# A change to a kernel

A Trainium2 kernel in Tile for eight cores. Each change is traced through the code before it is run; then its result is given, and at the end why.

## The inputs

From the reference program:

~~~python
D_MODEL = 1024
BATCH = 1
SEQ = 128
DEPTH = 2
DEC_BATCH = 1
DEC_SEQ = 256
PAST_LEN = 128
GRID_W = 64
HEAD_DIM = 64
D_ATT = D_MODEL // 2
D_CMLP = D_MODEL // 4
D_CONV = D_MODEL - D_ATT - D_CMLP
D_MIX = D_ATT + D_CMLP + D_CONV
H_ATT = D_ATT // HEAD_DIM
H_CMLP = D_CMLP // HEAD_DIM
CHUNK = 128
CONV_W = 3
NA_KH = 8
NA_KW = 16
NA_QB = 16
NA_KB = 32
D_IN = 3 * D_ATT + 2 * D_CMLP + 3 * D_CONV
D_FF = 2816
N_EXPERTS = 8
TOP_K = 2
N_MOD = 6
EPS = 1e-6
NEG_INF = -1e30
N_DENSE = (DEPTH + 1) // 2
N_MOE = DEPTH // 2
kernel_name = "hybrid_natten_gmlp_shortconv_dit_step"
_drawn_inputs = setup_float32
def setup_float32(seed: int = 0) -> dict:
    key = jax.random.key(0)
    ks = jax.random.split(key, 24)
    nrm = lambda k, shape, s: jax.random.normal(k, shape, jnp.float32) * s
    cache_shape = (DEC_BATCH, DEPTH, PAST_LEN, H_ATT, HEAD_DIM)
    return {
        'x_prompt': nrm(ks[0], (BATCH, SEQ, D_MODEL), 1.0),
        'x_sample': nrm(ks[1], (DEC_BATCH, DEC_SEQ, D_MODEL), 1.0),
        'cache_k': nrm(ks[2], cache_shape, 1.0),
        'cache_v': nrm(ks[3], cache_shape, 1.0),
        'c': nrm(ks[4], (DEC_BATCH, D_MODEL), 1.0),
        'c_ctx': nrm(ks[5], (D_MODEL,), 1.0),
        'w_ada': nrm(ks[6], (DEPTH, D_MODEL, N_MOD * D_MODEL), 0.5 * D_MODEL ** -0.5),
        'b_ada': nrm(ks[7], (DEPTH, N_MOD * D_MODEL), 0.01),
        'norm_g': 1.0 + nrm(ks[8], (DEPTH, 4, D_MODEL), 0.01),
        'w_in': nrm(ks[9], (DEPTH, D_MODEL, D_IN), D_MODEL ** -0.5),
        'w_out': nrm(ks[10], (DEPTH, D_MIX, D_MODEL), D_MIX ** -0.5),
        'rpb': nrm(ks[11], (DEPTH, H_ATT, 2 * NA_KH - 1, 2 * NA_KW - 1), 0.1),
        'g_v': 1.0 + nrm(ks[12], (DEPTH, D_CMLP), 0.01),
        'w_s': nrm(ks[13], (DEPTH, H_CMLP, CHUNK, CHUNK), CHUNK ** -0.5),
        'b_s': 1.0 + nrm(ks[14], (DEPTH, H_CMLP, CHUNK), 0.01),
        'w_conv': nrm(ks[15], (DEPTH, D_CONV, CONV_W), CONV_W ** -0.5),
        'w_ffn_gu': nrm(ks[16], (N_DENSE, D_MODEL, 2 * D_FF), D_MODEL ** -0.5),
        'w_ffn_d': nrm(ks[17], (N_DENSE, D_FF, D_MODEL), D_FF ** -0.5),
        'w_router': nrm(ks[18], (N_MOE, D_MODEL, N_EXPERTS), D_MODEL ** -0.5),
        'w_moe_gu': nrm(ks[19], (N_MOE, N_EXPERTS, D_MODEL, 2 * D_FF), D_MODEL ** -0.5),
        'w_moe_d': nrm(ks[20], (N_MOE, N_EXPERTS, D_FF, D_MODEL), D_FF ** -0.5),
    }
def setup_float32(seed=0):
    import zlib
    import numpy as np
    out = dict(_drawn_inputs(seed))
    spreads = {}
    factors = {'rpb': 200.0,
     'g_v': 141.561,
     'b_s': 200.0,
     'cache_k': 8.0,
     'cache_v': 5.527,
     'norm_g': 2.875}
    for name, (base, spread) in spreads.items():
        noise = np.random.default_rng([zlib.crc32(name.encode()), seed]).standard_normal(out[name].shape)
        drawn = base * np.exp(spread * noise) if base else spread * noise
        out[name] = __import__('jax').numpy.asarray(drawn.astype(out[name].dtype))
    for name, factor in factors.items():
        out[name] = (out[name] * factor).astype(out[name].dtype)
    return out
def setup_inputs():
    return {k: jnp.asarray(v).astype(jnp.bfloat16) for k, v in setup_float32(0).items()}
~~~

## The kernel

This version passes the check below. Parts that the changes do not touch are left out, as marked.

~~~python
import numpy as np
import ml_dtypes
import concourse.bass as bass
from concourse import mybir
BF = mybir.dt.bfloat16
F32 = mybir.dt.float32
I32 = mybir.dt.int32
ALU = mybir.AluOpType
AF = mybir.ActivationFunctionType
AX = mybir.AxisListType
GROUPS = [list(range(8))]
ALL = ("core_a", "core_b", "hbm")
PAIR = ("core_a", "core_b")
EPS = 1e-6
def input_shard_spec():
    return {
        "cache_k": (None, None, None, ALL, None),
        "cache_v": (None, None, None, ALL, None),
        "c": (None, ALL),
        "c_ctx": (ALL,),
        "w_ada": (None, ALL, None),
        "rpb": (None, ALL, None, None),
# ... lines 23 to 28 left out
def _window_mask():
    c = np.arange(64)
    start = np.clip(c - 8, 0, 48)
    valid = (c[None, :] >= start[:, None]) & (c[None, :] < start[:, None] + 16)
    m = np.where(valid, 0.0, -1e30).astype(np.float32)
    return np.tile(m, (2, 4)).astype(ml_dtypes.bfloat16)
def kernel(tc, ins, outs):
    nc = tc.nc
    V, S, G, T, SP = nc.vector, nc.scalar, nc.gpsimd, nc.tensor, nc.sync
    W = 384
    SYNC = mybir.DependencyInfo(mybir.DependencyClass.Sync, mybir.DependencyReason.DATA)
# ... lines 40 to 42 left out
    iota_d = nc.inline_tensor(np.tile(np.arange(1, W + 1), (128, 1)).astype(np.float16))
    tab_d = nc.inline_tensor(np.concatenate([np.eye(8), np.tile(7 - np.arange(8), (8, 1)), np.tile(np.arange(8), (8, 1))], 1).astype(np.float32))
    scr = [nc.dram_tensor(f"toep{l}", [64, 7, 128], BF) for l in range(2)]
# ... lines 46 to 52 left out
    ):
        psp = [psum_main]
        def ps(shape, dt=F32):
            n = int(np.prod(shape[1:]))
            full = psp[0].tile([128, 512 if dt == F32 else 1024], dt, name="ps", tag="ps")
            v = full[: shape[0], :n]
            if len(shape) == 3:
                v = v.rearrange("p (a b) -> p a b", a=shape[1])
            elif len(shape) == 4:
                v = v.rearrange("p (a b c) -> p a b c", a=shape[1], b=shape[2])
            return v
        def kt(shape, dt, name, tag=None):
            return keep.tile(shape, dt, name=name, tag=tag or name)
        hall = kt([128, 8, 8, 48], BF, "hall")
        rows = kt([128, 3, 1024], BF, "rows")
        grecv = kt([128, 3, 9], BF, "grecv")
        frecv = kt([128, 8, 384], BF, "frecv")
        orecv = kt([128, 8, 48], BF, "orecv")
        m0r = kt([128, 8, 32], F32, "m0r")
        m1r = kt([128, 8, 64], F32, "m1r")
        m2r = kt([128, 8, 96], F32, "m2r")
        ssr = [kt([128, 8, 3], F32, f"ssr{l}") for l in range(2)]
        kvr = [kt([128, 8, 128], BF, f"kvr{l}") for l in range(2)]
        shared = [hall, rows, grecv, frecv, orecv, m0r, m1r, m2r, *ssr, *kvr]
        dmy = kt([128, 2], F32, "dmy")
        V.memset(dmy[:], 1.0)
        wide = kt([128, 512], BF, "wide")
        V.memset(wide[:], 1.0)
        ones = wide[:, 0:128]
        onem = kt([128, 128], BF, "onem")
        V.memset(onem[:], 1.0 / 1024)
        zrow = kt([1, 128], BF, "zrow")
        V.memset(zrow[:], 0.0)
        epst = kt([128, 1], F32, "epst")
        V.memset(epst[:], EPS)
        mhalf = kt([128, 3], F32, "mhalf")
# ... lines 89 to 93 left out
        def table(func):
            S.activation(dmy[:, 1:2], dmy[:, 0:1], func)
        craw = kt([128, 2], BF, "craw")
        S.dma_start(out=craw[:, 0:1], in_=ins["c_ctx"][:].rearrange("(p o) -> p o", o=1))
        table(AF.Silu)
        wada = {}
        def load_ada(l, j):
            t = ring.tile([128, 2048], BF, name="w", tag="w")
            d = SP.dma_start(out=t[:], in_=ins["w_ada"][l, :, j * 2048:(j + 1) * 2048])
            wada[l, j] = t
            return d
        load_ada(0, 0)
        SP.dma_start(out=craw[:, 1:2], in_=ins["c"][0, :].rearrange("(p o) -> p o", o=1))
        csil = kt([128, 2], F32, "csil")
        S.activation(csil[:], craw[:], AF.Silu)
        table(AF.Abs_reciprocal_sqrt)
        ident = kt([128, 128], BF, "ident")
        stg1 = kt([96, 128], BF, "stg1", tag="stg1")
        xr = kt([128, 3, 1024], BF, "xr", tag="b0")
        SP.dma_start(out=xr[:, 0, :], in_=ins["x_prompt"][0])
        for t in range(2):
            SP.dma_start(out=xr[:, 1 + t, :], in_=ins["x_sample"][0, 128 * t:128 * t + 128, :])
        stg2 = kt([64, 128], BF, "stg2")
        SP.dma_start(out=ident[:], in_=ident_d[:, :])
        SP.dma_start(out=stg1[:], in_=ins["b_ada"][:, :].rearrange("l (n p) -> (l n) p", p=128))
        SP.dma_start(out=stg2[:], in_=ins["norm_g"][:, :, :].rearrange("l f (n p) -> (l f n) p", p=128))
# ... lines 120 to 122 left out
        def after(dma, send):
            tc.add_manual_dep(dma.ins, send, SYNC, reason="keep the DMA engines free for the exchange")
        def load_win(l, dep, mid=lambda: None):
            t = tmp.tile([128, 8, 352], BF, name="win", tag="win", bufs=1)
# ... lines 127 to 129 left out
            for i, (src, n, dst) in enumerate(offs):
                d = SP.dma_start(out=t[:, :, dst:dst + n],
                                 in_=w[l, :, bass.ds(pid * n + src, n)].rearrange("(k p) c -> p k c", p=128))
                if i == 0 and dep:
                    after(d, dep)
                if i == 4:
                    mid()
            return t
        def load_wout(l, dep=None, js=(0, 1, 2, 3)):
            ts = []
            w = ins["w_out"]
            for j in js:
                t = ring.tile([128, 2, 1024], BF, name="w", tag="w")
                d = SP.dma_start(out=t[0:64], in_=w[l, 128 * j:128 * j + 128, :].rearrange("(r p) n -> p r n", p=64))
                if j == js[0] and dep:
                    after(d, dep)
                SP.dma_start(out=t[64:96], in_=w[l, 512 + 64 * j:512 + 64 * j + 64, :].rearrange("(r p) n -> p r n", p=32))
                SP.dma_start(out=t[96:128], in_=w[l, 768 + 64 * j:768 + 64 * j + 64, :].rearrange("(r p) n -> p r n", p=32))
                ts.append(t)
            return ts
        moe_w = []
        am1w = kt([128, 2, 8, 256], BF, "am1w", tag="am1")
        ex_id = [pid]
        NF = (12, 10)
        def moe_tile(j):
            if j < 2:
                return am1w[:, j]
            if j == 12:
                return kt([128, 2, 1024], BF, "wx", tag="fs")
            if j == 13:
                return hall[:].rearrange("p a b c -> p (a b c)")[:, 0:2048].rearrange("p (k c) -> p k c", k=2)
            if j == 14:
                ahead.append(ring.tile([128, 8, 256], BF, name="w", tag="w"))
            if j == 18:
                return ahead[0]
            return ring.tile([128, 8, 256] if is_up(j) else [128, 2, 1024], BF, name="w", tag="w")
        def is_up(j):
            return j < 12 or 18 <= j < 28
        ahead = []
        moe_h = [0]
        def load_moe(n, dep=None):
            gu, wd = ins["w_moe_gu"], ins["w_moe_d"]
            for i in range(n):
                j, h = moe_h[0] // 2, moe_h[0] % 2
                moe_h[0] += 1
                if h == 0:
                    moe_w.append(moe_tile(j))
                t = moe_w[j]
                e, i2 = j // 18, j % 18
                if is_up(j):
                    c = e * 1536 + (i2 // 2) * 256 + (i2 % 2) * 2816
                    d = SP.dma_start(out=t[:, 4 * h:4 * h + 4, :],
                                     in_=gu[0, bass.ds(ex_id[e], 1), 512 * h:512 * h + 512, c:c + 256].rearrange("e (k p) c -> p (e k) c", p=128))
                else:
                    r = e * 1536 + (i2 - NF[e]) * 256 + 128 * h
                    d = SP.dma_start(out=t[:, h, :], in_=wd[0, bass.ds(ex_id[e], 1), r:r + 128, :].rearrange("e p n -> p (e n)"))
                if i == 0 and dep:
                    after(d, dep)
        def w_up(e, f):
            b, h = e * 18 + f // 2 * 2, (f % 2) * 128
            return moe_w[b][:, :, h:h + 128], moe_w[b + 1][:, :, h:h + 128]
        def w_down(e, f):
            return moe_w[e * 18 + NF[e] + f // 2][:, f % 2, :]
# ... lines 193 to 208 left out
        xo = kt([48, 1024], BF, "xo", tag="rsend")
        def load_toep(l, eng=SP):
            for h in range(2):
                for t in range(2):
                    src = bass.AP(scr[l], (3 - 2 * t - h) * 128 + 63, [[7 * 128 - 1, 64], [128, 4], [1, 64]])
                    eng.dma_start(out=toep2[h * 64:h * 64 + 64, l, t, :].rearrange("p (a b) -> p a b", a=4), in_=src)
        def mask_toep(l):
            G.tensor_tensor(toep2[:, l], toep2[:, l], mask[:].unsqueeze(1).broadcast_to([128, 2, 256]), ALU.add)
        def load_params_a():
            for l in range(2):
                SP.dma_start(out=scr[l][:, :, :], in_=pad[:, l])
            SP.dma_start(out=ckr[:], in_=ins["cache_k"][0, :, :, 0, :].rearrange("l t d -> t l d"))
            SP.dma_start(out=mask[:], in_=mask_d[:, :])
        def load_params_b():
            load_toep(0)
            load_ada(0, 1)
            SP.dma_start(out=wcv[:], in_=ins["w_conv"][:, :, :].rearrange("l c j -> c l j"))
            SP.dma_start(out=wsr[:], in_=ins["w_s"][:, 0].rearrange("l p q -> p l q"))
            SP.dma_start(out=gvb2[:], in_=ins["g_v"][:, :].unsqueeze(0).broadcast_to([128, 2, 32]))
            load_ada(0, 2)
            SP.dma_start(out=cv2[:], in_=ins["cache_v"][0, :, :, 0, :].rearrange("l t d -> t l d"))
            for l in range(2):
                SP.dma_start(out=bsr2[:, l, :].rearrange("p (c q) -> p c q", c=3), in_=ins["b_s"][l, 0:1, :].unsqueeze(1).broadcast_to([1, 3, 128]))
            SP.dma_start(out=xo[0:16, :], in_=ins["x_prompt"][0, bass.ds(pid * 16, 16), :])
            SP.dma_start(out=xo[16:48, :], in_=ins["x_sample"][0, bass.ds(pid * 32, 32), :])
        def load_moe_params():
            SP.dma_start(out=tri[:], in_=tri_d[:, :])
            SP.dma_start(out=iot[:], in_=iota_d[:, :])
            SP.dma_start(out=own[:], in_=tab_d[bass.ds(pid, 1), :].broadcast_to([128, 24]))
            SP.dma_start(out=wrr[:], in_=ins["w_router"][0].rearrange("(k p) e -> p k e", p=128))
        def warm(n):
            p = ps([128, 512])
            for _ in range(n):
                T.matmul(p, lhsT=ones, rhs=wide[:], start=True, stop=True)
        with tc.collective(replica_groups=GROUPS, shared_outs=[b[:] for b in shared], sems=28) as cc:
            semi = iter(range(28))
            def send(dst, src, pat, kind="repeat"):
                sem = cc.sems[next(semi)]
                inc = cc.remote_dma_broadcast_einops(dst, src, remote_sem=sem, **{kind: pat})
                cc.wait_inc(sem, inc, acquire=[dst])
                return cc.last_trigger.ins.name
            warm(8)
# ... lines 251 to 254 left out
            def ada_part(l, j, msend, off):
                p = ps([128, 16, 4])
                w = wada[l, j]
                for n in range(16):
                    T.matmul(p[:, n, :], lhsT=w[:, n * 128:(n + 1) * 128], rhs=chl[:], start=True, stop=True)
                return V.tensor_reduce(msend[:, off:off + 32].rearrange("p (n s) -> p n s", s=2),
                                p.rearrange("p n (h s) -> p n s h", h=2), AX.X, ALU.add)
            def ada_sum(l, i0, i1, recv):
                n = (i1 - i0) * 16
                mv = mod[l][:, i0:i1].rearrange("p i d s -> p (i d s)")
                V.tensor_reduce(mv, recv[:].rearrange("p r f -> p f r"), AX.X, ALU.add)
                bv = bT[:, l * 48 + i0 * 8:l * 48 + i1 * 8]
                V.tensor_tensor(mod[l][:, i0:i1].rearrange("p i d s -> p (i d) s"),
                                mod[l][:, i0:i1].rearrange("p i d s -> p (i d) s"),
                                bv.unsqueeze(2).broadcast_to([128, n // 2, 2]), ALU.add)
# ... lines 270 to 291 left out
            def root_recip(out, mean, scale=1.0):
                S.activation(out, mean, AF.Abs_reciprocal_sqrt, bias=epst[:mean.shape[0]], scale=scale)
            def rsqrt_mean(out, in_, scale, n):
                t = tmp.tile([128, 3], F32, name="rsm", tag="rsm")
                V.tensor_scalar(t[:in_.shape[0], :n], in_, scale, EPS, ALU.mult, ALU.add)
                G.tensor_tensor(out, t[:in_.shape[0], :n], mhalf[:in_.shape[0], :n], ALU.pow)
# ... lines 298 to 302 left out
            def gb(l, f):
                return gT[:, l, f, :].unsqueeze(2).broadcast_to([128, 8, 2])
# ... lines 305 to 332 left out
            def trans_k(l):
                p = ps([64, 128], BF)
                T.transpose(p, ckr[:, l, :], ident[:])
                V.tensor_copy(kcT[l][:], p)
            def trans_w(l):
                p = ps([128, 128], BF)
                T.transpose(p, wsr[:, l, :], ident[:])
                V.tensor_copy(wsT[l][:], p)
            def conv_diag(l):
                for j in range(3):
                    V.tensor_scalar(dw[l][:, j, :], ident[0:32, 0:32], wcf[:, l, j:j + 1], None, ALU.mult)
            def mix_params(l):
                V.scalar_tensor_tensor(Af[l][:], mod[l][:, 4], 1.0, gb(l, 2), ALU.add, ALU.mult)
                V.tensor_tensor(Gm[l][:], mod[l][:, 2], gb(l, 1), ALU.mult)
                V.tensor_tensor(Gf[l][:], mod[l][:, 5], gb(l, 3), ALU.mult)
            def split(fn):
                for s, a, b in ((0, 0, 16), (1, 16, 48)):
                    last = fn(s, slice(a, b))
                return last
            def mulvec(out, in_, vec):
                split(lambda s, c: V.tensor_tensor(out[:, :, c], in_[:, :, c], vec[:, :, s:s + 1].broadcast_to([128, 8, c.stop - c.start]), ALU.mult))
            def sum_sq(src):
                sq = tmp.tile([128, 8, 48], BF, name="sq", tag="sq", bufs=1)
                S.activation(sq[:], src, AF.Square)
                return sq
            def rms_col(sq):
                pc = ps([48, 1])
                for k in range(8):
                    T.matmul(pc, lhsT=sq[:, k, :], rhs=onem[:, 0:1], start=k == 0, stop=k == 7)
                r = tmp.tile([48, 1], F32, name="rr", tag="rr")
                root_recip(r[:], pc)
                return r
            def rms_wide(sq):
                pr = ps([128, 48])
                for k in range(8):
                    T.matmul(pr, lhsT=onem[:], rhs=sq[:, k, :], start=k == 0, stop=k == 7)
                r = tmp.tile([128, 48], F32, name="rw", tag="rw")
                S.activation(r[:], pr, AF.Abs_reciprocal_sqrt, bias=epst[:])
                return lambda n=8: r[:].unsqueeze(1).broadcast_to([128, n, 48])
            def gated(out, sq, pieces, vec, done=lambda k0, k1: None):
                for emit, k0, k1 in pieces:
                    y = emit(k0, k1)
                    S.activation(sq[:, k0:k1], y, AF.Square)
                    split(lambda s, c: V.tensor_tensor(out[:, k0:k1, c], y[:, :, c],
                                                       vec[:, k0:k1, s:s + 1].broadcast_to([128, k1 - k0, c.stop - c.start]), ALU.mult))
                    done(k0, k1)
            def residual(pieces, Gvec):
                sq = tmp.tile([128, 8, 48], BF, name="sq", tag="sq", bufs=1)
                yg = tmp.tile([128, 8, 48], F32, name="e0", tag="e0")
                gated(yg, sq, pieces, Gvec)
                warm(1)
                r = rms_wide(sq)
                warm(4)
                V.tensor_tensor(yg[:], yg[:], r(), ALU.mult)
                V.tensor_tensor(xT[:], xT[:], yg[:], ALU.add)
            def spread(dst, vec):
                for s_, a, b in ((0, 0, 16), (1, 16, 48)):
                    G.tensor_copy(dst[:, :, a:b], vec[:, :, s_:s_ + 1].broadcast_to([128, 8, b - a]))
            def prenorm(Avec, shx, out, nwarm):
                sq = sum_sq(xT[:])
                warm(1)
                xa = tmp.tile([128, 8, 48], F32, name="e0", tag="e0")
# ... lines 395 to 403 left out
            def blk(ap, off, n):
                return ap[:, off:off + n].rearrange("p (r t) -> p r t", r=8)
            nat = ((0, 16, 0, 128, 1), (16, 48, 128, 256, 131))
            def mixer(l, h, win, wo, hooks):
# ... lines 408 to 427 left out
                vmT = tmp.tile([32, 384], F32, name="vmT", tag="vmT", bufs=1)
                V.tensor_copy(vmT[:], pV[64:96])
                uG = tmp.tile([32, 384], F32, name="uG", tag="uG", bufs=1)
# ... lines 431 to 439 left out
                kT = tmp.tile([64, 384], BF, name="kT", tag="kT", bufs=1)
                qT = tmp.tile([64, 384], BF, name="qT", tag="qT", bufs=1)
                gvm = tmp.tile([128, 3, 32], F32, name="gvm", tag="gvm")
                sqv = tmp.tile([128, 3, 32], F32, name="sqv", tag="sqv")
# ... lines 444 to 449 left out
                vT = tmp.tile([64, 384], BF, name="vT", tag="vT", bufs=1)
                S.copy(vT[:], pV[0:64])
                table(AF.Exp)
                send(ssr[l][:], sv[:], "R p f -> S p R f")
                hooks["ssr"](es.ins.name)
                if l == 0:
                    V.tensor_copy(wcf[:], wcv[:])
# ... lines 457 to 459 left out
                for t in range(2):
                    T.matmul(pSs[t][:, 0:256], lhsT=ident[:], rhs=toep[l][t], start=True, stop=False)
                for t in range(2):
                    q = qT[:, 128 + 128 * t:256 + 128 * t]
                    pS = pSs[t]
                    T.matmul(pS[:, 0:256], lhsT=q, rhs=kT[:, 128:384], start=False, stop=True)
                    T.matmul(pS[:, 256:384], lhsT=q, rhs=kcT[l][:], start=True, stop=True)
                pS = ps([128, 128])
                T.matmul(pS, lhsT=qT[:, 0:128], rhs=kT[:, 0:128], start=True, stop=True)
                pR = ps([128, 3, 64], BF)
                for t in range(3):
                    T.transpose(pR[:, t, :], vT[:, t * 128:(t + 1) * 128], ident[0:64, 0:64])
                vr = tmp.tile([128, 3, 64], BF, name="vr", tag="vr", bufs=1)
                for t in range(2):
                    jobs.append((pSs[t], 3, [vr[:, 1, :], vr[:, 2, :], cv[l]], 128 + 128 * t))
                jobs.append((pS, 1, [vr[:, 0, :]], 0))
                cgs = tmp.tile([32, 384], F32, name="cgs", tag="cgs", bufs=1)
                V.tensor_copy(cgs[:], pB[32:64])
                warm(2)
                P, sm, rs, dg, nm, PT = [], [], [], [], [], []
                rv = tmp.tile([128, 3], F32, name="rv", tag="rv")
                gvg = tmp.tile([128, 3, 32], F32, name="gvg", tag="gvg")
                for i, (pS, nk, vals, off) in enumerate(jobs):
                    nm.append(tmp.tile([128, 1], F32, name="nm", tag=f"nm{i}"))
                    V.tensor_reduce(nm[i][:], pS, AX.X, ALU.max, negate=True)
                    P.append(tmp.tile([128, nk * 128], BF, name="P", tag=f"P{i}", bufs=1))
                    sm.append(tmp.tile([128, 1], F32, name="sm", tag=f"sm{i}"))
                    rs.append(tmp.tile([128, 1], F32, name="rs", tag=f"rs{i}"))
                    dg.append(tmp.tile([128, 128], BF, name="dg", tag=f"dg{i}", bufs=1))
                    PT.append(tmp.tile([128, nk, 128], BF, name="PT", tag=f"PT{i}", bufs=1))
                    S.activation(P[i][:], pS, AF.Exp, bias=nm[i][:], accum_out=sm[i][:])
                    if i == 0:
                        st = tmp.tile([128, 3], F32, name="st", tag="st")
                        V.tensor_reduce(st[:], ssr[l][:].rearrange("p r f -> p f r"), AX.X, ALU.add)
                        rsqrt_mean(rv[:], st[:], 1.0 / 256, 3)
                        V.tensor_tensor(gvg[:], gvm[:], gvb[l].unsqueeze(1).broadcast_to([128, 3, 32]), ALU.mult)
                vmf = tmp.tile([128, 3, 32], F32, name="vmf", tag="vmf")
                vmh = tmp.tile([128, 3, 32], BF, name="vmh", tag="vmh")
                vml = tmp.tile([128, 3, 32], BF, name="vml", tag="vml")
                rvb = rv[:].unsqueeze(2).broadcast_to([128, 3, 32])
                G.tensor_tensor(vmf[:], gvg[:], rvb, ALU.mult)
                def norm(i):
                    V.reciprocal(rs[i][:], sm[i][:])
                    V.tensor_scalar(dg[i][:], ident[:], rs[i][:], None, ALU.mult)
                pPs = {}
                def p_t(i):
                    nk = jobs[i][1]
                    pPs[i] = ps([128, nk, 128])
                    for j in range(nk):
                        T.matmul(pPs[i][:, j, :], lhsT=P[i][:, j * 128:(j + 1) * 128], rhs=dg[i][:], start=True, stop=True)
                def p_v(i):
                    pS, nk, vals, off = jobs[i]
                    for j in range(nk):
                        T.matmul(pO[:, off:off + 128], lhsT=vals[j], rhs=PT[i][:, j, :], start=j == 0, stop=j == nk - 1)
                pM = ps([32, 384])
                T.matmul(pM, lhsT=ones[0:1, 0:32], rhs=bsr[l], start=True, stop=False)
                V.tensor_copy(vr[:], pR)
                norm(0)
                norm(1)
# ... lines 519 to 525 left out
                p_t(0)
                S.copy(PT[0][:], pPs[0])
                p_t(1)
                V.tensor_copy(PT[1][:], pPs[1])
                p_t(2)
                S.copy(PT[2][:], pPs[2])
                V.tensor_tensor(vml[:], vmf[:], vmh[:], ALU.subtract)
                bgs = tmp.tile([32, 384], F32, name="bgs", tag="bgs", bufs=1)
                S.copy(bgs[:], pB[0:32])
                warm(1)
                for t in range(3):
# ... lines 537 to 543 left out
                oT = tmp.tile([128, 8, 48], BF, name="oT", tag="oT", bufs=1)
                for a, b, off, n, o in nat:
                    V.tensor_tensor(oT[96:128, :, a:b], blk(bgs, off, n), blk(pY, off, n), ALU.mult)
                pO = ps([64, 384])
                for i in (2, 0, 1):
                    p_v(i)
                for a, b, off, n, o in nat:
                    V.tensor_tensor(oT[64:96, :, a:b], blk(uG, off, n), blk(pM, off, n), ALU.mult)
                S.copy(oT[0:64, :, 0:16], pO[:, 0:128].rearrange("p (r t) -> p r t", r=8))
                eo = S.copy(oT[0:64, :, 16:48], pO[:, 128:384].rearrange("p (r t) -> p r t", r=8))
                send(orecv[:], oT[:], "R p S f -> S p R f", "rearrange")
                hooks["o"](eo.ins.name)
                kvs = kt([128, 128], BF, f"kvs{l}", tag="kvs")
                pK = ps([128, 64], BF)
                T.transpose(pK, kT[:, 0:128], ident[0:64, 0:64])
                S.copy(kvs[:, 0:64], pK)
                S.copy(kvs[:, 64:128], vr[:, 0, :])
                table(AF.Abs_reciprocal_sqrt)
                warm(1 if l else 4)
                def w_out(k0, k1):
                    p = ps([128, k1 - k0, 48])
                    for n in range(k0, k1):
                        for r in range(8):
                            T.matmul(p[:, n - k0, :], lhsT=wo[r // 2][:, r % 2, n * 128:(n + 1) * 128], rhs=orecv[:, r, :], start=r == 0, stop=r == 7)
                    return p
                send(kvr[l][:], kvs[:], "R p f -> S p R f")
                residual([(w_out, 0, 4), (w_out, 4, 8)], Gm[l])
            fs = kt([128, 8, 8, 48], BF, "fs")
            def send_f(n, fs):
                a, b = {3: (0, 4), 6: (4, 7), 7: (7, 8)}[n]
                return send(frecv[:].rearrange("p r (k t) -> p r k t", k=8)[:, :, a:b, :], fs[:, :, a:b, :], "R p S k t -> S p R k t", "rearrange")
            def reduce_f(k0, k1):
                p = ps([128, k1 - k0, 48])
                for a, b in ((0, 4), (4, 7), (7, 8)):
                    if k0 <= a < k1:
                        for r in range(8):
                            T.matmul(p[:, a - k0:b - k0, :], lhsT=ident[:], rhs=frecv[:, r, a * 48:b * 48].rearrange("p (k t) -> p k t", t=48), start=r == 0, stop=r == 7)
                return p
            f_pieces = [(reduce_f, 0, 4), (reduce_f, 4, 8)]
            wts = {}
            def l0_ssr(e):
                wts["wo0"] = load_wout(0, e)
                wo0.extend(wts["wo0"])
            def l0_o(e):
                for j in range(2):
                    ada_part(0, j + 1, m1s, 32 * j)
                send(m1r[:], m1s[:], "R p f -> S p R f")
                wts["wgu"] = []
                for j in range(4):
                    t = ring.tile([128, 2, 704], BF, name="w", tag="w")
                    for h in range(2):
                        d = SP.dma_start(out=t[:, :, h * 352:h * 352 + 352],
                                         in_=ins["w_ffn_gu"][0, 256 * j:256 * j + 256, bass.ds(pid * 352 + h * 2816, 352)].rearrange("(k p) c -> p k c", p=128))
                        if j == 0 and h == 0:
                            after(d, e)
                    wts["wgu"].append(t)
                wfd = []
                t = ring.tile([128, 2, 1024], BF, name="w", tag="w")
                (SP.dma_start(out=t[:], in_=ins["w_ffn_d"][0, 0:256, :].rearrange("(k p) n -> p k n", p=128)))
                wfd.append(t)
                t = ring.tile([128, 2, 1024], BF, name="w", tag="w")
                SP.dma_start(out=t[0:96, 0, :], in_=ins["w_ffn_d"][0, 256:352, :])
                wfd.append(t)
                wts["wfd"] = wfd
                p = ps([128, 8, 48], BF)
                for k in range(8):
                    T.transpose(p[:, k, :], xo[:, k * 128:(k + 1) * 128], ident[0:48, 0:48])
                S.copy(xT[:], p)
                ada_sum(0, 2, 6, m1r)
                mix_params(0)
                spread(shx, mod[0][:, 3])
            shx = kt([128, 8, 48], F32, "shx", tag="shx")
            m1s = kt([128, 64], F32, "m1s")
            m2s = kt([128, 96], F32, "m2s")
            wo0, wo1 = [], []
            mixer(0, lambda k, s: hT0[:, k, :], win0, wo0, {"ssr": l0_ssr, "o": l0_o})
            wgu, wfd = wts["wgu"], wts["wfd"]
            hs = kt([128, 8, 48], BF, "hs0")
            e = prenorm(Af[0], shx, hs, 8)
            table(AF.Silu)
            for j in range(3):
                d = load_ada(1, j)
                if j == 0:
                    after(d, e)
            win1 = load_win(1, None)
            load_toep(1)
# ... lines 630 to 635 left out
            aT = tmp.tile([128, 3, 384], BF, name="aTf", tag="aTf", bufs=1)
            for f in range(3):
                m = 128 if f < 2 else 96
                pg = ps([128, 8, 48])
                pu = ps([128, 8, 48])
                for ks in ((0, 4), (4, 8)) if f == 0 else ((0, 8),):
                    for p, c in ((pg, 0), (pu, 352)):
                        for k in range(*ks):
                            T.matmul(p[:m], lhsT=wgu[k // 2][:, k % 2, c + f * 128:c + f * 128 + m], rhs=hall[:, :, k, :], start=k == 0, stop=k == 7)
                g = kt([128, W], F32, f"gf{f}", tag=f"gt{f}")
                S.activation(g[:m], pg[:m].rearrange("p a b -> p (a b)"), AF.Silu)
                V.tensor_tensor(aT[:m, f, :], g[:m], pu[:m].rearrange("p a b -> p (a b)"), ALU.mult)
            table(AF.Abs_reciprocal_sqrt)
            for j in range(3):
                ada_part(1, j, m2s, 32 * j)
            send(m2r[:], m2s[:], "R p f -> S p R f")
            for n in range(8):
                p = ps([128, 8, 48])
                for f in range(3):
                    m = 128 if f < 2 else 96
                    T.matmul(p, lhsT=wfd[f // 2][:m, f % 2, n * 128:(n + 1) * 128], rhs=aT[:m, f, :], start=f == 0, stop=f == 2)
                e = (V.tensor_copy if n % 2 else S.copy)(fs[:, :, n, :], p).ins.name
                if n in (3, 6, 7):
                    send_f(n, fs)
            wo1.extend(load_wout(1, e, (2, 3)))
            load_moe(4)
            ada_sum(1, 0, 6, m2r)
            V.scalar_tensor_tensor(Am[1][:], mod[1][:, 1], 1.0, gb(1, 0), ALU.add, ALU.mult)
            mix_params(1)
# ... lines 665 to 679 left out
            V.tensor_copy(ctab[:], p)
            load_moe(7, e)
            def l1_ssr(e):
                load_moe(8, e)
            def l1_o(e):
                load_moe(11, e)
            mixer(1, lambda k, s: hall[:, :, k, 16:48] if s else hall[:, :, k, 0:16], win1, wo1, {"ssr": l1_ssr, "o": l1_o})
            pus = [ps([128, 512]) for i in range(3)]
            gts = [kt([128, W], F32, f"gm{i}", tag=f"gt{i}") for i in range(3)]
            for i in range(3):
                G.memset(gts[i][:], 0.0)
                S.copy(pus[i][:, 0:W], gts[i][:])
            xa = tmp.tile([128, 8, 48], F32, name="e0", tag="e0")
            sq = sum_sq(xT[:])
# ... lines 694 to 700 left out
            xb = tmp.tile([128, 8, 48], F32, name="e0", tag="e0")
# ... lines 702 to 706 left out
            def xtok_t(a, b):
                for k in range(a, b):
                    T.matmul(px[k // 4][:, k % 4 * 128:k % 4 * 128 + 128], lhsT=xT[:, k, :], rhs=identF[:], start=True, stop=True)
            xtok_t(0, 2)
            lg = tmp.tile([48, 8], F32, name="lg", tag="lg")
            V.scalar_tensor_tensor(lg[:], pL, r[:], ctab[:], ALU.mult, ALU.add)
            top = tmp.tile([48, 8], F32, name="top", tag="top")
            V.max(top[:], lg[:])
            nm1 = tmp.tile([48, 1], F32, name="nm1", tag="nm1")
            V.tensor_scalar(nm1[:], top[:, 0:1], -1.0, None, ALU.mult)
            ex = tmp.tile([48, 8], F32, name="ex", tag="ex")
# ... lines 718 to 721 left out
            for k in range(8):
                T.transpose(pt[k // 4][:, k % 4 * 128:k % 4 * 128 + 128], hb[:, k, :], ident[:])
            S.copy(rsend[:, 0:512], pt[0])
            S.copy(rsend[:, 512:1024], pt[1])
            sel = tmp.tile([48, 8], F32, name="sel", tag="sel")
            den = tmp.tile([48, 1], F32, name="den", tag="den")
# ... lines 728 to 733 left out
            for h in range(2):
                S.copy(xtok[:, h * 512:h * 512 + 512], px[h])
            sem = cc.sems[next(semi)]
            inc = 0
            for b in range(3):
                inc += cc.remote_dma_broadcast_einops(grecv[:, b, :], gsend[16 * b:16 * b + 16], remote_sem=sem, rearrange="R p S f -> S (R p) f")
            cc.wait_inc(sem, inc, acquire=[grecv[:]])
            sem = cc.sems[next(semi)]
            inc = 0
            for b in range(3):
                inc += cc.remote_dma_broadcast_einops(rows[:, b, :], rsend[16 * b:16 * b + 16, :], remote_sem=sem, repeat="R p f -> S (R p) f")
                if b == 0:
                    first = cc.last_trigger.ins.name
            cc.wait_inc(sem, inc, acquire=[rows[:]])
            load_moe(36 - moe_h[0], first)
            m01 = kt([128, 3, 9], BF, "m01")
            V.tensor_scalar(m01[:], grecv[:], 0.0, None, ALU.is_gt)
            pP = ps([128, 4, 9])
            for b in range(3):
                T.matmul(pP[:, 3, :], lhsT=ones, rhs=m01[:, b, :], start=b == 0, stop=b == 2)
            for b in range(3):
                for c in range(b):
                    T.matmul(pP[:, b, :], lhsT=ones, rhs=m01[:, c, :], start=c == 0, stop=False)
                T.matmul(pP[:, b, :], lhsT=tri[:], rhs=m01[:, b, :], start=b == 0, stop=True)
            warm(4)
            cnt = kt([1, 3], I32, "cnt")
# ... lines 760 to 762 left out
            V.scalar_tensor_tensor(q1[:], pP[:, 0:3, :], 1.0, m01[:], ALU.add, ALU.mult)
            oneh = kt([128, 2, 3, W], BF, "oneh", tag="b1")
            def width(x):
                for eng in (T, S, V):
                    n = eng.value_load(cnt[0:1, x:x + 1])
                    eng.move_shape([eng.shape_register(x)], [[(1, n), (0, 1), (0, 1), (0, 1)]])
            for r in range(3):
                V.tensor_scalar(oneh[:, 0, r, :], iot[:], q1[:, r, 0:1], None, ALU.is_equal)
            width(0)
            cn = kt([128, 9], F32, "cn")
# ... lines 773 to 778 left out
            V.tensor_reduce(rank[:], gt8[:], AX.X, ALU.add)
            rc = kt([128, 1], F32, "rc")
            V.scalar_tensor_tensor(key[:], rank[:], 1.0, own[:, 0:8], ALU.mult, ALU.mult, accum_out=rc[:])
            V.tensor_scalar(rc[:], rc[:], -1.0, 7.0, ALU.mult, ALU.add)
            ph = kt([128, 8], F32, "ph")
            V.tensor_scalar(ph[:], rank[:], rc[:], None, ALU.is_equal)
            V.scalar_tensor_tensor(key[0:1, :], ph[0:1, :], 1.0, own[0:1, 16:24], ALU.mult, ALU.mult, accum_out=cf[:, 3:4])
            V.tensor_copy(cnt[:, 2:3], cf[:, 3:4])
            V.scalar_tensor_tensor(key[0:1, :], ph[0:1, :], 1.0, cn[0:1, 1:9], ALU.mult, ALU.mult, accum_out=cf[:, 1:2])
            V.tensor_scalar(cnt[:, 1:2], cf[:, 1:2], 1.0, None, ALU.max)
            ex_id.append(SP.value_load(cnt[0:1, 2:3], min_val=0, max_val=7))
            load_moe(30)
            for l in range(2):
                SP.dma_start(out=outs[2][0, l].rearrange("t h d -> t h d"), in_=kvr[l][:, :, 0:64])
                SP.dma_start(out=outs[3][0, l].rearrange("t h d -> t h d"), in_=kvr[l][:, :, 64:128])
            phb = ph[:].unsqueeze(1).broadcast_to([128, 3, 8])
            pick = kt([128, 3, 8], F32, "pick")
            qe = kt([128, 3], F32, "qe")
            def slots_e1():
                V.tensor_tensor(pick[:], q1[:, :, 1:9], phb, ALU.mult)
                V.tensor_reduce(qe[:], pick[:], AX.X, ALU.add)
                for r in range(3):
                    V.tensor_scalar(oneh[:, 1, r, :], iot[:], qe[:, r:r + 1], None, ALU.is_equal)
            def dy(eng, ap, reg):
                return ap.shape_from_register(eng.shape_register(reg))
            def copy_dy(i, out, in_, reg):
                if i % 2:
                    V.tensor_copy(dy(V, out, reg), dy(V, in_, reg))
                else:
                    S.activation(dy(S, out, reg), dy(S, in_, reg), AF.Copy)
            warm(1)
            he = [kt([128, 8, W], BF, f"he{e}", tag=("b0", "b2")[e]) for e in range(2)]
            def gather(e, k):
                p = ps([128, W])
                for r in range(3):
                    T.matmul(dy(T, p, e), lhsT=rows[:, r, k * 128:(k + 1) * 128], rhs=dy(T, oneh[:, e, r, :], e), start=r == 0, stop=r == 2)
                copy_dy(k if e else 0, he[e][:, k, :], p, e)
            for k in range(8):
                gather(0, k)
            wid = kt([1, 5], I32, "wid")
            cfs = kt([1, 2, 2], F32, "cfs")
            V.tensor_copy(cf[:, 0:1], cn[0:1, 0:1])
            V.tensor_reduce(cf[:, 2:3], cf[:, 0:2], AX.X, ALU.max)
            G.tensor_scalar(wid[:, 0:2], cf[:, 0:2], 128.0, 127.0, ALU.is_gt, ALU.mult)
            G.tensor_scalar(wid[:, 2:3], cf[:, 2:3], 256.0, 127.0, ALU.is_gt, ALU.mult)
            G.tensor_scalar(wid[:, 0:3], wid[:, 0:3], 1.0, None, ALU.add)
            for x in range(2):
                G.tensor_scalar(cfs[:, x], cf[:, 0:2], 128.0 + 128 * x, 128.0, ALU.is_gt, ALU.mult)
            G.tensor_tensor(cfs[:, 0], cfs[:, 0], cfs[:, 1], ALU.add)
            G.tensor_scalar(wid[:, 3:5], cfs[:, 0], 128.0, None, ALU.add)
            ohT = tmp.tile([128, 2, 3, 384], BF, name="ohT", tag="win", bufs=1)
            gf = kt([128, 2, 3], F32, "gf")
            def gate_map(e):
                if e == 0:
                    V.tensor_copy(gf[:, 0], grecv[:, :, 0])
                    V.tensor_tensor(pick[:], grecv[:, :, 1:9], phb, ALU.mult)
                    V.tensor_reduce(gf[:, 1], pick[:], AX.X, ALU.add)
                for r in range(3):
                    G.tensor_scalar(oneh[:, e, r, :], oneh[:, e, r, :], gf[:, e, r:r + 1], None, ALU.mult)
            def slot_map(e, c):
                p = ps([128, 384], BF)
                for r in range(3):
                    T.transpose(p[:, r * 128:(r + 1) * 128], oneh[:, e, r, c * 128:(c + 1) * 128], ident[:])
                S.activation(ohT[:, e, c, :], p, AF.Copy)
            am = [kt([128, NF[e], W], BF, f"am_{e}", tag=f"am{e}") for e in range(2)]
            for e in range(2):
                for f in range(NF[e]):
                    wg, wu = w_up(e, f)
                    i = e * 12 + f
                    pg = ps([128, W])
                    pu = pus[i % 3][:, 0:W]
                    g = gts[i % 3]
                    for k in range(8):
                        T.matmul(dy(T, pg, e), lhsT=wg[:, k, :], rhs=dy(T, he[e][:, k, :], e), start=k == 0, stop=k == 7)
                    for k in range(8):
                        T.matmul(dy(T, pu, e), lhsT=wu[:, k, :], rhs=dy(T, he[e][:, k, :], e), start=k == 0, stop=k == 7)
                    S.activation(dy(S, g[:], e), dy(S, pg, e), AF.Silu)
                    V.tensor_tensor(am[e][:, f, :], g[:], pu, ALU.mult)
                    if i == 1:
                        slots_e1()
                    if i == 3:
                        width(1)
                    if 4 <= i < 12:
                        gather(1, i - 4)
                    if i in (5, 12):
                        gate_map(i // 12)
                    if 13 <= i < 16 or 18 <= i < 21:
                        slot_map(i // 18, (i - 13) % 5)
                    if i in (12, 13, 14):
                        c = i - 12
                        n = T.value_load(wid[0:1, c:c + 1])
                        T.move_shape([T.shape_register(2 + c), T.shape_register(5 + c)],
                                     [[(1, n), (0, 1), (0, 1), (0, 1)], [(1, n), (128, 3), (0, 1), (0, 1)]])
                    if i in (12, 14):
                        c = (i - 12) // 2
                        n = S.value_load(wid[0:1, 3 + c:4 + c])
                        S.move_shape([S.shape_register(8 + c)], [[(1, n), (0, 1), (0, 1), (0, 1)]])
            table(AF.Abs_reciprocal_sqrt)
            fT = [kt([128, 8, W], BF, "fT0", tag="b0"), tmp.tile([128, 3, W], BF, name="fT1", tag="aTf", bufs=1)]
            fs2 = kt([128, 8, 8, 48], BF, "fs2", tag="fs")
            fr = [kt([128, 8, 384], BF, "fr0", tag="b1"), kt([128, 3, 384], BF, "fr1", tag="b2")]
            G.memset(fT[0][:], 0.0)
            G.memset(fT[1][:], 0.0)
            G.memset(fr[0][:], 0.0)
            G.memset(fr[1][:], 0.0)
            def down(e, n):
                p = ps([128, W])
                for f in range(NF[e]):
                    T.matmul(dy(T, p, e), lhsT=w_down(e, f)[:, n * 128:(n + 1) * 128], rhs=dy(T, am[e][:, f, :], e), start=f == 0, stop=f == NF[e] - 1)
                copy_dy(1 if e else n, fT[e][:, n % 3 if e else n, :], p, e)
            def to_slots(e, n):
                m = n % 3 if e else n
                p = ps([128, 384])
                T.matmul(p[:, 0:128], lhsT=fT[e][:, m, 0:128], rhs=ident[:], start=True, stop=True)
                for c in (1, 2):
                    T.matmul(dy(T, p[:, c * 128:c * 128 + 128], 2 + e if c == 1 else 4), lhsT=fT[e][:, m, c * 128:c * 128 + 128],
                             rhs=dy(T, ident[:], 2 + e if c == 1 else 4), start=True, stop=True)
                S.activation(dy(S, fr[e][:, m, :], 8 + e), dy(S, p, 8 + e), AF.Copy)
            def to_tokens(n):
                p = ps([128, 384])
                m = (n, n % 3)
                for e in range(2):
                    T.matmul(p, lhsT=fr[e][:, m[e], 0:128], rhs=ohT[:, e, 0, :], start=e == 0, stop=False)
                for c in (1, 2):
                    for e in range(2):
                        rg = 5 + e if c == 1 else 7
                        T.matmul(dy(T, p, rg), lhsT=fr[e][:, m[e], c * 128:c * 128 + 128], rhs=dy(T, ohT[:, e, c, :], rg), start=False, stop=c == 2 and e == 1)
                S.activation(fs2[:, :, n, :].rearrange("p s (b t) -> p s b t", b=3), p.rearrange("p (b s t) -> p s b t", b=3, s=8), AF.Copy)
                if n in (3, 6, 7):
                    send_f(n, fs2)
            for n in range(8):
                down(0, n)
                if n:
                    to_slots(0, n - 1)
            to_slots(0, 7)
            for n in range(8):
                down(1, n)
                if n:
                    to_slots(1, n - 1)
                if n > 1:
                    to_tokens(n - 2)
            to_slots(1, 7)
            to_tokens(6)
            to_tokens(7)
            sq = tmp.tile([128, 8, 48], BF, name="sq", tag="sq", bufs=1)
            yb = kt([128, 8, 48], BF, "yb", tag="hb")
            pt = [ps([48, 512], BF) for _ in range(2)]
            def y_rows(k0, k1):
                if k0 == 0:
                    warm(4)
                for k in range(k0, k1):
                    T.transpose(pt[k // 4][:, k % 4 * 128:k % 4 * 128 + 128], yb[:, k, :], ident[:])
            gated(yb, sq, f_pieces, Gf[1], y_rows)
            r = rms_col(sq)
            osend = kt([48, 1024], BF, "osend", tag="rsend")
            for h in range(2):
                c = slice(512 * h, 512 * h + 512)
                V.scalar_tensor_tensor(osend[:, c], pt[h], r[:], xtok[:, c], ALU.mult, ALU.add)
                for b in range(3):
                    sem = cc.sems[next(semi)]
                    inc = cc.remote_dma_broadcast_einops(rows[:, b, c], osend[16 * b:16 * b + 16, c], remote_sem=sem, repeat="R p f -> S (R p) f")
                    cc.wait_inc(sem, inc, acquire=[rows[:, b, c]])
            for h in range(2):
                c = slice(512 * h, 512 * h + 512)
                SP.dma_start(out=outs[0][0][:, c], in_=rows[:, 0, c])
                for b in range(2):
                    (S if b else SP).dma_start(out=outs[1][0].rearrange("(r b t) d -> b r t d", r=8, b=2)[b][:, :, c], in_=rows[:, b + 1, c])
~~~

## The check

Each version is built for the chip and then run in the instruction-level simulator with its race detector on. The run must end, and the outputs must be finite and agree with the reference within bounds. A version can fail by a data race, a semaphore race, a deadlock, NaN or inf, wrong values, a read of memory that it has not written, or a refusal by the build. The simulator fills memory that was never written with NaN and refuses most reads of bytes that still belong to an earlier tile. Tile gives a tile its slot at its first write; tiles of one tag take their slots in the order in which the code first writes them, while other ready work may be reordered; a deadlock over slots is found when the kernel is built.

## Change 1, to the kernel above

~~~diff
--- before.py
+++ after.py
@@ -72,8 +72,8 @@
         m1r = kt([128, 8, 64], F32, "m1r")
         m2r = kt([128, 8, 96], F32, "m2r")
         ssr = [kt([128, 8, 3], F32, f"ssr{l}") for l in range(2)]
-        kvr = [kt([128, 8, 128], BF, f"kvr{l}") for l in range(2)]
-        shared = [hall, rows, grecv, frecv, orecv, m0r, m1r, m2r, *ssr, *kvr]
+        kvr = kt([128, 8, 256], BF, "kvr")
+        shared = [hall, rows, grecv, frecv, orecv, m0r, m1r, m2r, *ssr, kvr]
         dmy = kt([128, 2], F32, "dmy")
         V.memset(dmy[:], 1.0)
         wide = kt([128, 512], BF, "wide")
@@ -553,11 +553,10 @@
                 eo = S.copy(oT[0:64, :, 16:48], pO[:, 128:384].rearrange("p (r t) -> p r t", r=8))
                 send(orecv[:], oT[:], "R p S f -> S p R f", "rearrange")
                 hooks["o"](eo.ins.name)
-                kvs = kt([128, 128], BF, f"kvs{l}", tag="kvs")
                 pK = ps([128, 64], BF)
                 T.transpose(pK, kT[:, 0:128], ident[0:64, 0:64])
-                S.copy(kvs[:, 0:64], pK)
-                S.copy(kvs[:, 64:128], vr[:, 0, :])
+                S.copy(kvs[:, l, 0:64], pK)
+                S.copy(kvs[:, l, 64:128], vr[:, 0, :])
                 table(AF.Abs_reciprocal_sqrt)
                 warm(1 if l else 4)
                 def w_out(k0, k1):
@@ -566,9 +565,9 @@
                         for r in range(8):
                             T.matmul(p[:, n - k0, :], lhsT=wo[r // 2][:, r % 2, n * 128:(n + 1) * 128], rhs=orecv[:, r, :], start=r == 0, stop=r == 7)
                     return p
-                send(kvr[l][:], kvs[:], "R p f -> S p R f")
                 residual([(w_out, 0, 4), (w_out, 4, 8)], Gm[l])
             fs = kt([128, 8, 8, 48], BF, "fs")
+            kvs = kt([128, 2, 128], BF, "kvs")
             def send_f(n, fs):
                 a, b = {3: (0, 4), 6: (4, 7), 7: (7, 8)}[n]
                 return send(frecv[:].rearrange("p r (k t) -> p r k t", k=8)[:, :, a:b, :], fs[:, :, a:b, :], "R p S k t -> S p R k t", "rearrange")
@@ -605,6 +604,7 @@
                 SP.dma_start(out=t[0:96, 0, :], in_=ins["w_ffn_d"][0, 256:352, :])
                 wfd.append(t)
                 wts["wfd"] = wfd
+                load_moe(1)
                 p = ps([128, 8, 48], BF)
                 for k in range(8):
                     T.transpose(p[:, k, :], xo[:, k * 128:(k + 1) * 128], ident[0:48, 0:48])
@@ -788,9 +788,6 @@
             V.tensor_scalar(cnt[:, 1:2], cf[:, 1:2], 1.0, None, ALU.max)
             ex_id.append(SP.value_load(cnt[0:1, 2:3], min_val=0, max_val=7))
             load_moe(30)
-            for l in range(2):
-                SP.dma_start(out=outs[2][0, l].rearrange("t h d -> t h d"), in_=kvr[l][:, :, 0:64])
-                SP.dma_start(out=outs[3][0, l].rearrange("t h d -> t h d"), in_=kvr[l][:, :, 64:128])
             phb = ph[:].unsqueeze(1).broadcast_to([128, 3, 8])
             pick = kt([128, 3, 8], F32, "pick")
             qe = kt([128, 3], F32, "qe")
@@ -803,9 +800,9 @@
                 return ap.shape_from_register(eng.shape_register(reg))
             def copy_dy(i, out, in_, reg):
                 if i % 2:
-                    V.tensor_copy(dy(V, out, reg), dy(V, in_, reg))
+                    return V.tensor_copy(dy(V, out, reg), dy(V, in_, reg))
                 else:
-                    S.activation(dy(S, out, reg), dy(S, in_, reg), AF.Copy)
+                    return S.activation(dy(S, out, reg), dy(S, in_, reg), AF.Copy)
             warm(1)
             he = [kt([128, 8, W], BF, f"he{e}", tag=("b0", "b2")[e]) for e in range(2)]
             def gather(e, k):
@@ -836,9 +833,11 @@
                 for r in range(3):
                     G.tensor_scalar(oneh[:, e, r, :], oneh[:, e, r, :], gf[:, e, r:r + 1], None, ALU.mult)
             def slot_map(e, c):
-                p = ps([128, 384], BF)
+                p = ps([128, 384])
                 for r in range(3):
-                    T.transpose(p[:, r * 128:(r + 1) * 128], oneh[:, e, r, c * 128:(c + 1) * 128], ident[:])
+                    rg = 4 if c == 2 else 2 + e
+                    a, b = p[:, r * 128:(r + 1) * 128], ident[:]
+                    T.matmul(dy(T, a, rg) if c else a, lhsT=oneh[:, e, r, c * 128:(c + 1) * 128], rhs=dy(T, b, rg) if c else b, start=True, stop=True)
                 S.activation(ohT[:, e, c, :], p, AF.Copy)
             am = [kt([128, NF[e], W], BF, f"am_{e}", tag=f"am{e}") for e in range(2)]
             for e in range(2):
@@ -864,8 +863,8 @@
                         gate_map(i // 12)
                     if 13 <= i < 16 or 18 <= i < 21:
                         slot_map(i // 18, (i - 13) % 5)
-                    if i in (12, 13, 14):
-                        c = i - 12
+                    if i in (9, 10, 11):
+                        c = i - 9
                         n = T.value_load(wid[0:1, c:c + 1])
                         T.move_shape([T.shape_register(2 + c), T.shape_register(5 + c)],
                                      [[(1, n), (0, 1), (0, 1), (0, 1)], [(1, n), (128, 3), (0, 1), (0, 1)]])
@@ -885,7 +884,7 @@
                 p = ps([128, W])
                 for f in range(NF[e]):
                     T.matmul(dy(T, p, e), lhsT=w_down(e, f)[:, n * 128:(n + 1) * 128], rhs=dy(T, am[e][:, f, :], e), start=f == 0, stop=f == NF[e] - 1)
-                copy_dy(1 if e else n, fT[e][:, n % 3 if e else n, :], p, e)
+                return copy_dy(1 if e else n, fT[e][:, n % 3 if e else n, :], p, e).ins.name
             def to_slots(e, n):
                 m = n % 3 if e else n
                 p = ps([128, 384])
@@ -912,7 +911,13 @@
                     to_slots(0, n - 1)
             to_slots(0, 7)
             for n in range(8):
-                down(1, n)
+                e = down(1, n)
+                if n == 0:
+                    send(kvr[:], kvs[:].rearrange("p l f -> p (l f)"), "R p f -> S p R f")
+                    after(cc.last_trigger, e)
+                    for l in range(2):
+                        SP.dma_start(out=outs[2][0, l].rearrange("t h d -> t h d"), in_=kvr[:, :, l * 128:l * 128 + 64])
+                        SP.dma_start(out=outs[3][0, l].rearrange("t h d -> t h d"), in_=kvr[:, :, l * 128 + 64:l * 128 + 128])
                 if n:
                     to_slots(1, n - 1)
                 if n > 1:
~~~

### Trace

**1. Inventory, in diff order.**
- `kvr` becomes one `[128, 8, 256]` BF tile instead of two `[128, 8, 128]` tiles. `shared` follows it.
- In the mixer, the per-layer `kvs{l}` tile goes and the copies write `kvs[:, l, ...]`.
- The mixer's `send(kvr[l]...)` is removed, which takes out two semaphores and their waits.
- `kvs = kt([128, 2, 128])` is made after `fs`.
- `l0_o` gains `load_moe(1)`.
- Output DMAs for `outs[2]` and `outs[3]` leave the place after `load_moe(30)`.
- `copy_dy` returns its instruction and `down` that instruction's name.
- `slot_map` uses an F32 PSUM tile and matmuls against `ident`, with register widths for `c` 1 and 2.
- The `T.move_shape` of registers 2-7 moves from `i` 12-14 to 9-11.
- At `n == 0` of the second down loop there is one `send` of `kvr`, an `after` on its trigger, and the four output DMAs.

**2. Names and shapes of kvs and kvr.** Is `kvs` bound when the mixer runs? `kvs = kt(...)` stands in the enclosing scope before `mixer(0, ...)`, and `mixer` no longer assigns the name, so it is a free variable that resolves. Layer 0 writes `kvs[:, 0, 0:64]` and `kvs[:, 0, 64:128]`; layer 1 writes `kvs[:, 1, ...]`. All 256 columns on 128 partitions are written before the send. The source `"p l f -> p (l f)"` is `[128, 256]` and the destination is `[128, 8, 256]`, so pattern `R p f -> S p R f` gives f = 256. Layer `l` lands at `l * 128`, where the DMAs read `l*128 : l*128+64` for K and the next 64 columns for V. The indices agree. Space: `kvr` was 2 × 2048 bytes and is now 4096; `kvs` grows from 256 to 512 bytes.

**3. Semaphores and the late send.** `sems=28` is an upper count for `next(semi)`. One send replaces two, so the iterator is consumed once less and cannot run out. The new send has its own semaphore and `acquire=[dst]`; the output DMAs follow it in program order and read `kvr`. `kvr` is written once per source core at column block R and no earlier reader exists. No write-after-read against a peer arises.

`after(cc.last_trigger, e)` becomes `add_manual_dep(cc.last_trigger.ins, e, SYNC)`. Here `e` is the name of the copy in `down(1, 0)`, traced before the trigger. Can it form a cycle? `down(1, 0)` needs `am[1]`, the weights and `fT[1]`, none of which depends on `kvr`. The SP loads of `load_moe(30)` stand before these output DMAs, so they are not queued behind them. No cycle shows.

The rebound `e` and `l` at the outer level are harmless: `to_slots`, `to_tokens` and `down` take `e` as a parameter or bind it in their own loop.

**4. load_moe counts.** Halves formerly reached 4, 11, 19, 30, 36, 66. Now they reach 1, 5, 12, 20, 31, 36, 66, since `36 - moe_h[0]` gives 5. The final 66 halves are 33 tiles = 18 + 15, as before.

Half 0 goes to `am1w[:, 0]`, which takes no ring slot. The call in `l1_o` now reaches half 30, so tile `j = 15` takes a ring slot there rather than after `first`. It follows `ahead` and `j = 14` in both versions, so the tag's order is unchanged. Could its slot wait jam the machine? The earlier ring tiles other than the MoE weights are released by `ada_part`, the FFN matmuls and `w_out` of layers 0 and 1. `w_out` of layer 1 needs `wo1` and `orecv`, whose printed loads and send stand before that DMA. The ring's `bufs` is in left-out lines, so no exact slot number can be given; no printed dependency makes a release wait on `j = 15`.

**5. Register timing.** `wid` is computed by GpSimd before the expert loop. At `i` = 9, 10, 11 TensorE loads `wid[0:1, 0..2]` and sets registers (2, 5), (3, 6), (4, 7). The first `slot_map` is at `i = 13`, so all are set. The other `dy(T, ...)` uses in that span take registers 0 and 1. For expert 1, `rg` is 3 at `c = 1` and 4 at `c = 2`, matching `to_slots`.

**6. The slot_map arithmetic.** `lhsT=oneh[:, e, r, c*128:...]` is `[128 tokens, 128 slots]` and `rhs=ident` is `[128, 128]`. The product is `[slots, tokens]`, the same transpose as before. BF operands into F32 PSUM are legal, and 384 × 4 = 1536 bytes fit a 2048-byte bank. Each `start=True` only clears bits, not data, as the Trainium skill's PSUM page states, and the three groups are complete in themselves, so nothing accumulates wrongly.

**7. How wide are the writes?** Register `2 + c` has shape `(1, n)`. `wid[:, 0:2]` is `(count > 128) * 127 + 1` and `wid[:, 2:3]` is `(max > 256) * 127 + 1`. So `n` is 128 or 1. With `n = 1`, each matmul writes one column: columns 0, 128 and 256 of `p`. The following line is `S.activation(ohT[:, e, c, :], p, AF.Copy)`, which reads all 384 columns. Who writes the other 381? Nothing in `slot_map`: `p = ps([128, 384])` is a fresh tile with no memset.

**8. Does n = 1 occur?** There are 384 tokens with two choices each, 768 in all. Three experts above 256 would need at least 771, so at most two exceed 256. `wid[2]` on a core tests its own expert and one paired by rank. At most two experts can set it, each as some core's own expert and as one core's paired expert, so at most four of eight cores have `n = 128` at `c = 2`. At least four have `n = 1`. The trip at `i = 15` (`e = 0, c = 2`) therefore reads 381 unwritten columns on those cores whatever the routing. Where an own count is at most 128, `i = 14` (`c = 1`) does so already.

**9. Could the extra columns be covered?** `to_tokens` reads `ohT` under `dy` with registers 5-7, so only column 0 of each block is used when `n = 1`. The final sums would not be hurt by garbage there. But the ScalarE read itself is not narrowed. Compare the sibling places: `to_slots` narrows its read with `dy(S, p, 8 + e)`; `down` and `gather` read through `copy_dy`; the full read of `pu` goes to the long-lived `pus`, filled beforehand by `S.copy(pus[i][:, 0:W], gts[i][:])`. `slot_map` has neither protection. The `ps` slots have been rotated by many earlier tiles, so those columns hold an earlier tile's bytes, and never-written ones would be NaN. The stated check refuses such a read.

**10. Remaining places.** The returns in `copy_dy` are instruction objects with `.ins`, as used elsewhere on `V.tensor_copy` and `S.copy`. The removed output DMAs have replacements covering both layers.

**11. Weighing.** The KV rework, the load shift and the register move close. The full-width ScalarE read in `slot_map` does not, and it is certain on at least four cores. Left-out lines include the PSUM pool sizes, but these decide only which earlier tile's bytes are met. The forecast is a refused read of stale PSUM at the `S.activation(ohT...)` line, at `i = 14` or `i = 15`.

Verdict before the run: it reads memory that it has not written, or goes out of bounds (chance of passing: 10 in 100).

### Result

The version read memory that it had not written, or went out of bounds.

~~~text
concourse.bass_interp.WorkerFailure: Worker process crashed during simulation: 1 (exit code 1), 2 (exit code 1), 3 (exit code 1), 4 (exit code 1), 5 (exit code 1), 6 (exit code 1), 7 (exit code 1), 8 (exit code 1)
Worker 1 raised RuntimeError: Attempt to read data for psum tensor ps_2155 (id: 146) accessed memory that's potentially conflicting with
- ps_1604 (line 57, id: 112)
- ps_2071 (line 57, id: 141)
~~~

## Trying a fix

Step 7's fault: `ps_2155` is the reader, evidently `slot_map`'s `p`, while `ps_1604` and `ps_2071` are earlier tiles. `S.activation(ohT...)` needs 384 written columns when `n` is 1. Step 9's prefilled `pus` supplies them, keeping the narrow matmuls; narrowing the read would need more ScalarE registers.

~~~diff
--- before.py
+++ after.py
@@ -834,5 +834,5 @@
                     G.tensor_scalar(oneh[:, e, r, :], oneh[:, e, r, :], gf[:, e, r:r + 1], None, ALU.mult)
             def slot_map(e, c):
-                p = ps([128, 384])
+                p = pus[c][:, 0:384]
                 for r in range(3):
                     rg = 4 if c == 2 else 2 + e
~~~

Each `pus` tile has columns 0 to 383 filled before the loop, so the full read finds finite values it owns. When `n` is 1 `to_tokens` uses only column 0 of each block. Vector has already been issued its read of `pus[c]`, and later `pu` matmuls wait for ScalarE. Stale columns reaching `am` lie beyond the width `down` reads. The remaining risk is a second fault, in the late `kvr` send or the earlier loads. Chance of passing: 77 in 100.

The patched version passed the check.

The run confirms that the read now meets only bytes `pus[c]` owns; the patched version was not run on a chip. The patch cures the fault and keeps the narrow matmuls. When `n` is 1 the full read still meets columns that these matmuls did not write, but they now hold older values of the same tile, and `to_tokens` skips them as before. It gives up a fresh tile: at `i` = 13, 14, 15 and 18, the `pu` matmuls that next use the same `pus` tile wait for `slot_map`'s ScalarE copy, which stays 384 columns wide. No other printed place needs mending.

## Why change 1 failed

Most reads, this one among them, may not meet bytes of an earlier tile; the rule comes from the check. Before the change, three full `T.transpose` calls wrote every column that ScalarE read. A chip run is not shown, but the code indicates that only the checker objects: the stale columns are merely copied into `ohT`, and `to_tokens` skips them through registers 5 to 7.

The trace in hindsight. Step 7 decided it, and step 9 named the `pus` prefill that the patch uses. Step 8's count of at most four cores with `n` = 128 at `c` = 2 assumes that each expert is paired once; some of the lines behind `rank` are left out. Step 4's ring reasoning rests on an unseen `bufs`. Its remark that `j = 15` follows `ahead` holds for the `tile()` calls only: a tile takes its slot at its first write, and `ahead` is first written as tile 18, after tile 15, in both versions. The step also leaves out that tile `j = 2` now takes its ring slot in `load_moe(4)`. The patched version keeps the new load counts, the late `kvr` send and the early registers, which settles the doubt about the ring, because a deadlock over slots is found when the kernel is built; it does not show the pairing of the experts. The message does not say whether `c` was 1 or 2.

To carry over. When the writer of a fresh tile is narrowed, for example by a shape register, check that every reader of that tile stays within the written columns, or that the rest was written to that tile before the read.
